# A change to a kernel

A Trainium2 kernel in raw Bass. Each change is traced through the code before it is run; then its result is given, and at the end why.

## The inputs

From the reference program:

~~~python
D_MODEL = 1024
BATCH = 1
SEQ = 512
DEPTH = 2
D_MIX = D_MODEL
W_CONV = D_MIX // 4
W_GLA = D_MIX // 4
W_MLA = D_MIX // 4
W_CFM = D_MIX // 4
SC_WIDTH = 3
GLA_HEADS = 4
GLA_DV = W_GLA // GLA_HEADS
GLA_DK = GLA_DV // 2
GLA_LOWRANK = 16
GLA_TAU = 16.0
GLA_CHUNK = 64
MLA_HEADS = 4
MLA_V_DIM = W_MLA // MLA_HEADS
MLA_NOPE = 64
MLA_ROPE = 32
MLA_Q_RANK = 256
MLA_KV_RANK = 128
ROPE_BASE = 10000.0
Q_BLOCK = 128
CFM_WIDTH = 31
D_FF = 2816
FFN_CONV_WIDTH = 3
DN_ALPHA = (2.0 * DEPTH) ** 0.25
DN_BETA = (8.0 * DEPTH) ** -0.25
EPS = 1e-5
SPLIT_SIZES = (
    W_CONV, W_CONV, W_CONV,
    GLA_HEADS * GLA_DK, GLA_HEADS * GLA_DK, W_GLA, W_GLA,
    GLA_LOWRANK, GLA_LOWRANK,
    MLA_Q_RANK, MLA_KV_RANK, MLA_ROPE,
    2 * W_CFM,
)
D_IN = sum(SPLIT_SIZES)
DEPTH_2 = 1
CTX_LEN = 256
GRID_W = 64
MIX_W = 2 * D_MODEL
SSD_HEADDIM = 64
SSD_W = 3 * MIX_W // 4
SSD_HEADS = SSD_W // SSD_HEADDIM
SSD_GROUPS = 4
SSD_HPG = SSD_HEADS // SSD_GROUPS
SSD_STATE = 128
def setup_inputs(seed=0):
    out = dict(first_inputs(seed))
    for name, value in second_inputs(seed + 1).items():
        if name != "x":
            out[name + "_2"] = value
    return out
def setup_inputs(seed=0):
    import zlib
    import numpy as np
    out = dict(_drawn_inputs(seed))
    spreads = {}
    factors = {'b_gla_a': 8.0,
     'g_gla_head': 6.704,
     'g_mla_q': 6.305,
     'g_mla_kv': 4.272,
     'g_cfm_ln': 5.17,
     'b_cfm_ln': 4.92,
     'g_branch': 3.417,
     'ctx_2': 7.158,
     'c_ctx_2': 8.0,
     'b_mod_2': 2.88,
     'norm1_w_2': 5.312,
     'norm2_w_2': 3.384,
     'conv_b_2': 21.996,
     'd_skip_2': 35.232,
     'ssd_norm_w_2': 6.205,
     'pool_scale_2': 2.799,
     'router_b_2': 6.975,
     'b1_2': 24.877,
     'b2_2': 64.0,
     'final_norm_w_2': 8.148}
    for name, (base, spread) in spreads.items():
        noise = np.random.default_rng([zlib.crc32(name.encode()), seed]).standard_normal(out[name].shape)
        drawn = base * np.exp(spread * noise) if base else spread * noise
        out[name] = jnp.asarray(drawn.astype(out[name].dtype))
    for name, factor in factors.items():
        out[name] = (out[name] * factor).astype(out[name].dtype)
    return out
~~~

## The kernel

This version passes the check below. Parts that the changes do not touch are left out, as marked.

~~~python
from contextlib import ExitStack
import numpy as np
import concourse.bass as bass
from concourse import mybir
P = 128
T = 512
TB = T // P
D = 1024
KD = D // P
DEPTH = 2
D_FF = 2816
KF = D_FF // P
HEADS = 4
# ... lines 14 to 18 left out
SUB = 16
# ... lines 20 to 35 left out
GW = HPG * HEAD_W
# ... lines 37 to 53 left out
TILE = 1024
# ... lines 55 to 72 left out
def offsets(spec, start=0):
    out, at = {}, start
# ... lines 75 to 84 left out
PROJ = ["a0", "a1", "gate0", "gate1", "misc", "ckv", "cq0", "cq1", "q", "k",
        "b0", "b1", "c0", "c1", "h0", "h1", "gg0", "gg1"]
SLOT = {n: i for i, n in enumerate(PROJ)}
class Count:
    def __init__(self, key, found, prefix=()):
        self.key, self.found, self.prefix, self.n = key, found, prefix, 0
    def note(self, *name):
        self.found[self.prefix + name] = (self.key, self.n)
# ... lines 93 to 101 left out
def build(nc, io, marks, found):
    with ExitStack() as ctx:
# ... lines 104 to 107 left out
        pe_done, act_done, dve_done = sem("pe_done"), sem("act_done"), sem("dve_done")
# ... lines 109 to 125 left out
        s_used = sem("weight_tile_used")
# ... lines 127 to 134 left out
        hT = sb("hT", [P, KD, T])
        x_at = -(-nc.sbuf_base // 32) * 32
        xT = sb("xT", [P, KD, T])
        sq = sb("sq", [P, KD, T])
# ... lines 139 to 153 left out
        def col(l, name, i=0):
            a = COMMON_AT[name][0] if l is None else at_ + l * LAYER_N + LAYER_AT[name][0]
            return cols[:, a + i:a + i + 1]
# ... lines 157 to 169 left out
        proj = rows(len(PROJ))
# ... lines 171 to 228 left out
        def squares(width):
            if width == T:
                return sq[:]
            return sq[:, 0:KD * width // T, :].rearrange("p k t -> p (k t)").rearrange("p (k t) -> p k t", t=width)
# ... lines 233 to 277 left out
        def when(*name):
            return marks[name][1] if marks is not None else 1
        def reached(*name):
            return (sems[marks[name][0]], marks[name][1]) if marks is not None else (pe_done, 1)
# ... lines 282 to 293 left out
        def _(sp):
            sp.dma_start(consts[:], io["consts"]).then_inc(s_in, 16)
            sp.dma_start(cols[:], io["cols"]).then_inc(s_in, 16)
            sp.dma_start(xT[:], io["x"].rearrange("p (k t) -> p k t", t=T)).then_inc(s_in, 16)
# ... lines 298 to 308 left out
            def load(e, t, signal, count):
                if t < 2 * KD:
                    src = io["w1"][bass.ds(e * KD + t % KD, 1)].rearrange("a p n -> p (a n)")
                    src = src[:, t // KD * TILE:(t // KD + 1) * TILE]
                else:
                    src = io["w2"][bass.ds(e * KD + t - 2 * KD, 1)].rearrange("a p n -> p (a n)")
                sp.wait_ge(signal, count)
                sp.dma_start(ring[:, t % RING, :], src).then_inc(s_tile[t % RING], 16)
# ... lines 317 to 337 left out
            sp.dma_start(io["out"].rearrange("p (k t) -> p k t", t=T), xT[:]).then_inc(s_out, 16)
            sp.wait_ge(s_out, 16)
        @block.gpsimd
        def _(pool):
# ... lines 342 to 349 left out
            for half in range(2):
                for at, name, n in ((0, "b1", 2 * D), (2 * D, "b2", D)):
                    pool.dma_start(biases_raw[half * 32:half * 32 + 32, at:at + n], io[name]).then_inc(s_bias, 16)
# ... lines 353 to 436 left out
        def _(pe):
            did = Count("pe", found)
            state = {"job": 0, "tile": 0, "pending": 0, "stream": 0, "mod": 0}
            holder = [None] * 8
            def bank(*name):
                b = state["job"] % 8
                state["job"] += 1
                if holder[b] is not None:
                    pe.wait_ge(*reached("free", *holder[b]))
                holder[b] = name
                found[("bank",) + name] = ("bank", b)
                return banks[b]
            def mm(out, l, r, start, stop, *full):
                ins = nc.tensor.matmul(out, l, r, start=start, stop=stop)
                if full:
                    ins.then_inc(pe_done, did.up(("full",) + full))
                elif state["pending"]:
                    ins.then_inc(s_used, state["pending"])
                    state["pending"] = 0
            def loaded(index):
                n = state["tile"]
                state["tile"] += 1
# ... lines 459 to 461 left out
            def tile():
                if state["stream"] == MOD_AT:
                    state["stream"] += 6 * KD
                state["stream"] += 1
                return loaded(state["stream"] - 1)
            def modulation(part):
                out = bank("mod", part)
                first, n = MOD_PARTS[part]
                assert state["mod"] == first
                pe.wait_ge(act_done, when("csil"))
                for m in range(n):
                    w = loaded(MOD_AT + first + m).rearrange("p (k m) -> p k m", m=P)
                    for k in range(KD):
                        mm(out[:, 2 * m:2 * m + 2], w[:, k, :], csil[:, 2 * k:2 * k + 2], k == 0, k == KD - 1,
                           *(("mod", part) if (m, k) == (n - 1, KD - 1) else ()))
                    used()
# ... lines 478 to 508 stand in the diff
                chunks(("kswap", l), lambda k: w[:, k, 32:128], lambda k: hT[:, k, :], KD, 96)
                used()
                for name in PROJ[5:10]:
                    project(("proj", l, name))
                w0 = tile().rearrange("p (k m) -> p k m", m=MIX)
                w1 = tile().rearrange("p (k m) -> p k m", m=MIX)
                for b in range(TB):
                    out = bank("gv", l, b)
                    for k in range(KD):
                        mm(out[:, 0:MIX], hT[:, k, b * P:(b + 1) * P], (w0 if k < 4 else w1)[:, k % 4, :],
                           k == 0, k == KD - 1, *(("gv", l, b) if k == KD - 1 else ()))
                used(2)
                for name in PROJ[10:]:
                    project(("proj", l, name))
                wq = tile().rearrange("p (k n) -> p k n", k=2)
                wkv = tile()
# ... lines 525 to 530 stand in the diff
                for b in range(TB):
                    mm(bank("mv", l, b)[:, 0:MIX], ckv[:, b * P:(b + 1) * P], wkv[:, MIX:2 * MIX], True, True,
                       "mv", l, b)
                pe.wait_ge(dve_done, when("normed", ("q", l), 1))
                for h in range(HEADS):
                    chunks(("qh", l, h), lambda k: wq[:, k, h * P:h * P + 96], lambda k: cq[:, k, :], 2, 96)
                    chunks(("qswap", l, h), lambda k: wq[:, k, h * P + 32:h * P + P], lambda k: cq[:, k, :], 2, 96)
                for d in range(2):
                    chunks(("la", l, d), lambda k: wkv[0:32, 2 * MIX + d * P:2 * MIX + (d + 1) * P],
                           lambda k: proj[0:32, SLOT["misc"], :], 1)
                used(2)
                def scores(i):
                    pe.wait_ge(dve_done, when("query", l, i // TB))
                    chunks(("score", l, i), lambda k: qc[0:96, i // TB, i % TB * P:(i % TB + 1) * P],
                           lambda k: kc[0:96, i // TB, :], 1)
                def values(name, vals, probs_of, h):
                    o = DV * (h % 2)
                    out = bank(*name)
                    for s in range(TB):
                        mm(out[o:o + DV, :], vals[:, s, h * DV:(h + 1) * DV], probs_of(s), s == 0, s == TB - 1,
# ... lines 551 to 555 left out
                for i in range(HEADS * TB):
# ... lines 557 to 559 left out
                    out = bank("turn", l, i)
# ... lines 561 to 567 left out
                for j in range(TB):
                    modulation(("gla", l, j))
                    for d in range(2):
                        pe.wait_ge(dve_done, when("kdec", l, j, d))
                        out = bank("gdiag", l, j, d)
                        for i in range(NSUB):
                            mm(out[:, i * 64:(i + 1) * 64], kdec[:, d, i, :], qdiag[:, d, j, i * 64:(i + 1) * 64],
# ... lines 575 to 578 left out
                    for h in range(HEADS):
                        out = bank("goff", l, j, h)
                        hp = slice(DK * h, DK * (h + 1))
                        if j > 0:
                            mm(out[:, 0:j * P], khat[hp, 1, j % 2, :], qhat[hp, 1, j % 2, 0:j * P], True, True,
                               *(("goff", l, j, h) if j == TB - 1 else ()))
# ... lines 585 to 590 stand in the diff
                for c in range(2):
                    norm(("gla", l, c), sq, c, 1, const("heads64"), center=False)
                modulation(("cfm", l))
                norm(("cfm", l), proj, 0, 2, ones_mix)
                for b in range(4):
                    norm(("branch", l, b), sq, 2 * b, 2, ones_mix, center=False)
                for b in range(4):
                    pe.wait_ge(dve_done, when("normed", ("branch", l, b), 1))
                for m in range(KD):
# ... lines 600 to 609 stand in the diff
                    for k in range(KF):
                        if k % 8 == 0:
                            w = tile().rearrange("p (k m) -> p k m", m=P)
                        if m == 0:
                            pe.wait_ge(dve_done, when("act_ff", l, k))
                        mm(out[:], w[:, k % 8, :], act_ff[:, k, :], k == 0, k == KF - 1,
# ... lines 616 to 621 stand in the diff
            norm(("x1",), None, 0, KD, ones_d, center=False)
            for k in range(KD):
                pe.wait_ge(act_done, when("norm_out", ("ctx1",), k))
                pe.wait_ge(act_done, when("norm_out", ("x1",), k))
            def turn(c):
                for kind, n, src in (("x", TB, conv_x[:, c % 2] if c < XC else b_t[:, c - XC]),
                                     ("c", CB, conv_c[:, c % 2])):
                    pe.wait_ge(act_done, when("conv_out", kind, c))
                    out = bank("tok", kind, c)
                    for b in range(n):
                        ins = nc.tensor.transpose(out[:, b * P:(b + 1) * P], src[:, b * P:(b + 1) * P], ident)
                    ins.then_inc(pe_done, did.up(("full", "tok", kind, c)))
            w = tile().rearrange("p (k m) -> p k m", m=P)
            out = bank("dt")
            for b in range(NB):
                src, o = (xT, b * P) if b < TB else (hc, (b - TB) * P)
                for k in range(KD):
                    mm(out[:, b * DT_W:(b + 1) * DT_W], src[:, k, o:o + P], w[:, k, 0:DT_W], k == 0, k == KD - 1,
                       *(("dt",) if (b, k) == (NB - 1, KD - 1) else ()))
            used()
            for c in range(XC + 2 * GROUPS):
                w = tile().rearrange("p (k m) -> p k m", m=P)
                chunks(("chan", "x", c), lambda k: w[:, k, :], lambda k: xT[:, k, :], KD)
                if c < XC + GROUPS:
                    chunks(("chan", "c", c), lambda k: w[:, k, :], lambda k: hc[:, k, :], KD, width=CTX)
# ... lines 647 to 658 left out
            for s, (d, kind, b) in enumerate(SCAN):
                if kind == "x":
# ... lines 661 to 678 left out
                    for g in range(GROUPS):
                        if g == 0:
                            pe.wait_ge(dve_done, when("state", SCAN_PREV[s]))
# ... lines 682 to 689 left out
                for g in range(GROUPS):
                    src = (btok if kind == "x" else bctx)[:, b, g * P:(g + 1) * P]
# ... lines 692 to 700 left out
            for g in range(4):
                w = tile().rearrange("p (k m) -> p k m", m=P)
                chunks(("pool", g), lambda k: w[:, k, :], lambda k: xT[:, k, :], KD)
                used()
            w = tile()
            for g in range(4):
                pe.wait_ge(dve_done, when("pooled", g))
                mm(bank("poolw", g)[:], w[:, g * P:(g + 1) * P], pooled[:, g % 2, :], True, True, "poolw", g)
# ... lines 709 to 711 left out
            for c in range(XC):
                out = bank("yt", c)
# ... lines 714 to 716 left out
            for m in range(KD):
                out = bank("out2", m)
                for k in range(XC + 4):
# ... lines 720 to 722 left out
                        pe.wait_ge(act_done, when("mixed", k))
                    mm(out[:], w[:, k % 8, :], mixed[:, k, :], k == 0, k == XC + 3,
# ... lines 725 to 737 stand in the diff
            for b in range(TB):
                for half in range(2):
                    out = bank("h2t", b, half)
                    for k in range(4):
                        ins = nc.tensor.transpose(out[:, k * P:(k + 1) * P],
                                                  xT[:, half * 4 + k, b * P:(b + 1) * P], ident)
                    ins.then_inc(pe_done, did.up(("full", "h2t", b, half)))
            pe.wait_ge(dve_done, when("chosen"))
            out = bank("rank")
            for b in range(TB + 1):
                for c in range(min(b + 1, TB)):
                    mm(out[:, b * EXPERTS:(b + 1) * EXPERTS], const("before") if c == b else ones, chosen[:, c, :],
                       c == 0, c == min(b, TB - 1), *(("rank",) if (b, c) == (TB, TB - 1) else ()))
            n_tiles = io["wstream"].shape[0]
            while state["stream"] < n_tiles:
                tile()
                used()
            for b in range(8):
                if holder[b] is not None:
                    pe.wait_ge(*reached("free", *holder[b]))
                    holder[b] = None
            nc.tensor.matmul(banks[0][:, 0:2], ident, ident[:, 0:2], start=True, stop=True)\
              .then_inc(s_used, state["pending"])
# ... lines 761 to 839 left out
            for m in range(KD):
                out = bank("sums", m)
# ... lines 842 to 844 left out
            norm(("final",), None, 0, KD, ones_d, center=False)
        @block.scalar
        def _(act):
            did = Count("act", found)
            norms = []
            def deviation(tag, eps="eps", width=T, scale=1.0):
                if len(norms) >= 2:
                    act.wait_ge(dve_done, when("normed_all", norms[-2]))
                out = rstd[:, len(norms) % 2, 0:width]
                norms.append(tag)
                act.wait_ge(pe_done, when("full", "var", tag))
                act.wait_ge(act_done, did.n)
# ... lines 857 to 883 stand in the diff
                    act.wait_ge(act_done, did.n)
                    nc.scalar.activation(proj[:, SLOT[name], :], bank_of("proj", l, name)[:], func,
                        **kw).then_inc(act_done, did.up(("free", "proj", l, name), ("proj", l, name)))
                keep("a0"), keep("a1"), keep("gate0", ACT.Sigmoid), keep("gate1", ACT.Sigmoid)
                keep("misc")
                for i, name in enumerate(("ckv", "cq0", "cq1")):
                    tag, k = (("kv", l), 0) if i == 0 else (("q", l), i - 1)
                    act.wait_ge(pe_done, when("full", "proj", l, name))
                    act.wait_ge(act_done, did.n)
                    nc.scalar.activation(sq[:, i, :], bank_of("proj", l, name)[:], ACT.Square).then_inc(act_done,
                        did.up(("square", tag, k)))
                    keep(name)
                act.wait_ge(pe_done, when("full", "proj", l, "q"))
                act.wait_ge(act_done, did.n)
                nc.scalar.activation(proj[:, SLOT["q"], :], bank_of("proj", l, "q")[:], ACT.Copy,
                    scale=DK ** -0.5).then_inc(act_done, did.up(("free", "proj", l, "q"), ("proj", l, "q")))
# ... lines 900 to 905 left out
                for name in PROJ[10:16]:
# ... lines 907 to 963 left out
                for j in range(TB):
# ... lines 965 to 986 left out
                    for h in range(HEADS):
                        act.wait_ge(pe_done, when("full", "goff", l, j, h))
                        src = bank_of("goff", l, j, h)
# ... lines 990 to 999 left out
                for h in range(HEADS):
                    o = DV * (h % 2)
                    act.wait_ge(pe_done, when("full", "yb", l, h))
                    src = bank_of("yb", l, h)
                    act.wait_ge(act_done, did.n)
                    nc.scalar.activation(proj[o:o + DV, SLOT["b0"] + h // 2, :], src[o:o + DV, :],
                        ACT.Copy).then_inc(act_done, did.up(("free", "yb", l, h)))
                act.wait_ge(act_done, did.n)
                for c in range(2):
                    act.wait_ge(act_done, did.n)
                    nc.scalar.activation(sq[:, c, :], proj[:, SLOT["b0"] + c, :], ACT.Square).then_inc(act_done,
# ... lines 1011 to 1015 left out
                for b, ready in enumerate((("ya", l), ("yb_gated", l), None, None)):
                    if ready:
                        act.wait_ge(dve_done, when(*ready))
                    else:
                        act.wait_ge(act_done, did.n)
                    for k in range(2):
                        act.wait_ge(act_done, did.n)
                        nc.scalar.activation(sq[:, 2 * b + k, :], y[:, 2 * b + k, :], ACT.Square).then_inc(act_done,
# ... lines 1024 to 1051 left out
            for tag, src, width in ((("ctx1",), hc, CTX), (("x1",), hT, T)):
                if width == T:
                    act.wait_ge(pe_done, when("full", "var", ("ctx1",)))
                for k in range(KD):
                    act.wait_ge(act_done, did.n)
                    nc.scalar.activation(squares(width)[:, k, :], src[:, k, :], ACT.Square).then_inc(act_done,
# ... lines 1058 to 1072 left out
            def to_tokens(c):
                for kind, n, xd, bd in (("x", TB, xtok, btok), ("c", CB, xctx, bctx)):
                    dst, o = (xd, c * P) if c < XC else (bd, (c - XC) * P)
                    act.wait_ge(pe_done, when("full", "tok", kind, c))
# ... lines 1077 to 1081 left out
            for c in range(XC + 2 * GROUPS):
                for kind, pad, width in (("x", pad_x, T), ("c", pad_c, CTX)):
                    if kind == "c" and c >= XC + GROUPS:
                        continue
                    if c >= 2:
                        act.wait_ge(dve_done, when("conv", kind, c - 2))
                    act.wait_ge(pe_done, when("full", "chan", kind, c))
                    act.wait_ge(act_done, did.n)
                    nc.scalar.activation(pad[:, c % 2, 2:width + 2], bank_of("chan", kind, c)[:, 0:width],
                        ACT.Copy).then_inc(act_done, did.up(("free", "chan", kind, c), ("chan_kept", kind, c)))
# ... lines 1092 to 1100 left out
            nc.scalar.activation(dt[:], dt[:], ACT.Ln, bias=const("ones")[:, 0:1]).then_inc(act_done,
# ... lines 1102 to 1143 left out
            for b in range(TB):
                act.wait_ge(dve_done, when("gated", (SSD_W // 512 - 1) * TB + b))
                act.wait_ge(act_done, did.n)
                nc.scalar.activation(sq[:, 0:3, :].rearrange("p k t -> p (k t)"), ytok[:, b, :], ACT.Square,
# ... lines 1148 to 1165 left out
            for c in range(XC):
                act.wait_ge(pe_done, when("full", "yt", c))
# ... lines 1168 to 1176 stand in the diff
            shifted(("x2",), xT, xT, KD, lambda k: modv[:, 3 * KD + k, 0:1])
            for b in range(TB):
# ... lines 1179 to 1197 left out
            act.wait_ge(dve_done, when("normed_all", ("x2",)))
# ... lines 1199 to 1253 left out
            for k in range(KD):
                act.wait_ge(dve_done, when("summed", k))
                nc.scalar.activation(sq[:, k, :], hT[:, k, :], ACT.Square).then_inc(act_done, did.up(("square",
# ... lines 1257 to 1259 left out
        def _(dve):
            did = Count("dve", found)
            norms = []
            def modulated(part):
                first, n = MOD_PARTS[part]
                dve.wait_ge(pe_done, when("full", "mod", part))
                nc.vector.tensor_tensor(modv[:, first:first + n, :],
                    bank_of("mod", part)[:, 0:2 * n].rearrange("p (m c) -> p m c", c=2),
                    col2("b_mod", first, n).unsqueeze(2).to_broadcast([P, n, 2]), ALU.add).then_inc(dve_done,
                    did.up(("free", "mod", part)))
            def inverse(tag, width=T):
                out = rstd[:, len(norms) % 2, 0:width]
# ... lines 1272 to 1274 left out
                dve.wait_ge(dve_done, did.n)
                return out
# ... lines 1277 to 1284 stand in the diff
                if ("mean", tag) in MOD_PARTS:
# ... lines 1286 to 1292 stand in the diff
                if ("var", tag) in MOD_PARTS:
                    modulated(("var", tag))
# ... lines 1295 to 1306 left out
            nc.vector.memset(padc[:], 0.0).then_inc(dve_done, did.up(("zeros",)))
            nc.vector.memset(pads[:], 0.0).then_inc(dve_done, did.up())
# ... lines 1309 to 1315 stand in the diff
            dve.wait_ge(dve_done, did.n)
            for out, shift in ((sin_t, 0.0), (cos_t, 0.25)):
# ... lines 1318 to 1342 left out
                dve.wait_ge(dve_done, did.n)
            dve.wait_ge(act_done, when("sines"))
# ... lines 1345 to 1353 stand in the diff
                for c in range(2):
                    dve.wait_ge(act_done, when("proj", l, f"gate{c}"))
                    dve.wait_ge(dve_done, did.n)
                    nc.vector.tensor_tensor(padc[:, c, 15:T + 15], proj[:, SLOT["a0"] + c, :], proj[:,
                        SLOT["gate0"] + c, :], ALU.mult).then_inc(dve_done, did.up())
                dve.wait_ge(dve_done, did.n)
                conv([proj[:, SLOT["a0"] + c, :] for c in range(2)], lambda c: padc[:, c], CFM_TAPS,
                     lambda c, j: col(l, "cfm_w", c * CFM_TAPS + j))
                did.note("norm_in", ("cfm", l))
                dve.wait_ge(act_done, when("proj", l, "misc"))
                dve.wait_ge(dve_done, did.n)
                nc.vector.tensor_tensor(turned[q, 0, :], proj[q, SLOT["misc"], :], cos_t[q, :],
# ... lines 1366 to 1375 left out
                for c in range(2):
                    dve.wait_ge(act_done, when("proj", l, f"h{c}"))
                    dve.wait_ge(dve_done, did.n)
                    nc.vector.tensor_tensor(pads[:, c, 1:T + 1], proj[:, SLOT["c0"] + c, :], proj[:, SLOT["h0"] + c,
                        :], ALU.mult).then_inc(dve_done, did.up())
                dve.wait_ge(dve_done, did.n)
                conv([y[:, c, :] for c in range(2)], lambda c: pads[:, c], 3, lambda c, j: col(l, "sc_w", c * 3 + j))
                dve.wait_ge(dve_done, did.n)
                for c in range(2):
                    dve.wait_ge(dve_done, did.n)
                    nc.vector.tensor_tensor(y[:, c, :], y[:, c, :], proj[:, SLOT["b0"] + c, :],
                        ALU.mult).then_inc(dve_done, did.up(("ya", l)))
# ... lines 1388 to 1393 stand in the diff
                    dve.wait_ge(dve_done, did.n)
                    nc.vector.tensor_tensor(turned[q, 0, :], src[q, :], cos_t[q, :], ALU.mult).then_inc(dve_done,
                        did.up())
                    nc.vector.tensor_copy(qc[0:NOPE, h, :], src[0:NOPE, :]).then_inc(dve_done, did.up(("free", "qh",
# ... lines 1398 to 1406 left out
                for d in range(2):
                    dve.wait_ge(pe_done, when("full", "la", l, d))
                    dve.wait_ge(dve_done, did.n)
                    nc.vector.tensor_scalar(z_la[:, d, :], bank_of("la", l, d)[:], col(l, "gla_b", d), None,
# ... lines 1411 to 1465 left out
                for j in range(TB):
# ... lines 1467 to 1473 left out
                    for d in range(2):
                        if 0 < (TB - 1 - j, j)[d]:
# ... lines 1476 to 1481 left out
                            nc.vector.tensor_tensor(qhat[:, d, j % 2, t0:t1], qhat[:, d, j % 2, t0:t1], proj[:,
                                SLOT["q"], t0:t1], ALU.mult).then_inc(dve_done, did.up(("qhat", l, j, d)))
                    modulated(("gla", l, j))
                    for d, mask in enumerate((const("upto"), const("after"))):
                        dve.wait_ge(pe_done, when("full", "gdiag", l, j, d))
                        src = bank_of("gdiag", l, j, d)[:].rearrange("p (i h t) -> p h i t", h=HEADS, t=SUB)
                        m = mask.rearrange("p (i t) -> p i t", t=SUB).unsqueeze(1).to_broadcast([P, HEADS, NSUB, SUB])
                        dve.wait_ge(dve_done, did.n)
                        nc.vector.tensor_tensor(dtmp[:, d].rearrange("p (h i t) -> p h i t", h=HEADS, t=SUB), src, m,
                            ALU.mult).then_inc(dve_done, did.up(("free", "gdiag", l, j, d)))
                    dve.wait_ge(dve_done, did.n)
                    for g, am in enumerate((amat01, amat23)):
# ... lines 1494 to 1496 left out
                            g * MIX:(g + 1) * MIX].rearrange("p (h t) -> p h t", h=2), ALU.add).then_inc(dve_done,
                            did.up())
# ... lines 1499 to 1504 stand in the diff
                    nc.vector.scalar_tensor_tensor(out=o, in0=o, scalar=col(l, "gla_head_g", c), in1=inverse(("gla",
                        l, c)), op0=ALU.mult, op1=ALU.mult).then_inc(dve_done, did.up(("normed_all", ("gla", l, c))))
                    dve.wait_ge(dve_done, did.n)
                    dve.wait_ge(dve_done, did.n)
                    nc.vector.tensor_tensor(y[:, 2 + c, :], o, proj[:, SLOT["gg0"] + c, :],
                        ALU.mult).then_inc(dve_done, did.up(("yb_gated", l)))
                centre(("cfm", l), proj, 2)
                modulated(("cfm", l))
                scaled(("cfm", l), proj, proj, 2, lambda k: col(l, "cfm_g", k))
                dve.wait_ge(act_done, when("norm_out", ("cfm", l), 1))
                for b in range(4):
                    scaled(("branch", l, b), yn[:, 2 * b:2 * b + 2, :], y[:, 2 * b:2 * b + 2, :], 2,
                           lambda k: col(l, "branch_g", 2 * b + k))
                for m in range(KD):
                    dve.wait_ge(pe_done, when("full", "mix", l, m))
# ... lines 1520 to 1526 stand in the diff
                dve.wait_ge(pe_done, when("full", "mix", l, KD - 1))
                nc.vector.memset(ubuf[:, :, 0:1], 0.0).then_inc(dve_done, did.up())
                nc.vector.memset(ubuf[:, :, T + 1:T + 2], 0.0).then_inc(dve_done, did.up(("pads_ff", l)))
                for c in range(KF):
                    for v in range(2):
# ... lines 1532 to 1535 left out
                        w = lambda j: col(l, "ffn_w", (v * KF + c) * FFN_TAPS + j)
# ... lines 1537 to 1554 left out
                for m in range(KD):
                    dve.wait_ge(pe_done, when("full", "down", l, m))
# ... lines 1557 to 1563 stand in the diff
            for i, (section, which, name) in enumerate(((1, 1, "norm1_w"), (1, 0, "norm1_w"), (4, 0, "norm2_w"))):
                dve.wait_ge(dve_done, did.n)
                nc.vector.scalar_tensor_tensor(out=gains[:, i, :], in0=modv[:, section * KD:(section + 1) * KD,
                    which], scalar=1.0, in1=col2(name, 0, KD), op0=ALU.add, op1=ALU.mult).then_inc(dve_done,
                    did.up())
# ... lines 1569 to 1575 stand in the diff
            nc.vector.memset(padc[:], 0.0).then_inc(dve_done, did.up())
            nc.vector.memset(pads[:], 0.0).then_inc(dve_done, did.up(("pads2",)))
            rms_scaled(("ctx1",), hc, hc, lambda k: gains[:, 0, k:k + 1], CTX)
            rms_scaled(("x1",), xT, hT, lambda k: gains[:, 1, k:k + 1])
# ... lines 1580 to 1588 left out
            def convolve(c):
                kinds = [("x", pad_x, conv_x, T), ("c", pad_c, conv_c, CTX)][:2 if c < XC + GROUPS else 1]
                for kind, pad, dst, width in kinds:
                    dve.wait_ge(act_done, when("chan_kept", kind, c))
# ... lines 1593 to 1632 left out
            for s, (d, kind, b) in enumerate(SCAN):
# ... lines 1634 to 1704 left out
                for g in range(GROUPS):
                    st = states[:, d, g * GW:(g + 1) * GW]
                    dve.wait_ge(pe_done, when("full", "st", s, g))
                    src = bank_of("st", s, g)[:, 0:GW]
                    if first:
                        dve.wait_ge(dve_done, did.n)
                        nc.vector.tensor_copy(st, src).then_inc(dve_done, did.up(("free", "st", s, g), ("state", s)))
                    else:
                        dve.wait_ge(dve_done, did.n)
                        nc.vector.tensor_tensor(st, st, src, ALU.add).then_inc(dve_done, did.up(("free", "st", s, g),
# ... lines 1715 to 1756 left out
            for m in range(KD):
                dve.wait_ge(pe_done, when("full", "out2", m))
# ... lines 1759 to 1765 stand in the diff
            nc.vector.memset(logits[:, :, EXPERTS:], NO_LOGIT).then_inc(dve_done, did.up())
            nc.vector.memset(sought[:, :, TOP_K:], NO_LOGIT).then_inc(dve_done, did.up())
# ... lines 1768 to 1803 left out
            src = bank_of("rank")
# ... lines 1805 to 1930 left out
            for m in range(KD):
                dve.wait_ge(pe_done, when("full", "sums", m))
                nc.vector.scalar_tensor_tensor(out=hT[:, m, :], in0=bank_of("sums", m), scalar=modv[:, 5 * KD + m, 0:1],
                    in1=hT[:, m, :], op0=ALU.mult, op1=ALU.add).then_inc(dve_done, did.up(("summed", m),
                    ("free", "sums", m)))
            rms_scaled(("final",), xT, hT, lambda k: col2("final_w", k))
# ... lines 1937 to 1948 stand in the diff
        first += n
    assert first == 6 * KD, first
# ... lines 1951 to 1981 left out
def layer_tiles(inp, l):
    w = inp["w_in"][l]
    zeros = lambda n: np.zeros((D, n), w.dtype)
    cut, at = {}, 0
# ... lines 1986 to 1999 left out
    up = np.zeros((P, 512), w.dtype)
# ... lines 2001 to 2055 left out
def kernel(**inputs):
# ... lines 2057 to 2059 left out
    def program(marks):
        nc = _bacc.Bacc("TRN2", target_bir_lowering=False, num_devices=1)
        io = {n: nc.dram_tensor(f"in_{n}", a.shape, mybir.dt.from_np(a.dtype), kind="ExternalInput").ap()
              for n, a in arrays.items()}
        io["out"] = nc.dram_tensor("out_h", (P, KD * T), F32, kind="ExternalOutput").ap()
# ... lines 2065 to 2071 left out
~~~

## The check

Each version is built for the chip and then run in the instruction-level simulator with its race detector on. The run must end, and the outputs must be finite and agree with the reference within bounds. A version can fail by a data race, a semaphore race, a deadlock, NaN or inf, wrong values, a read of memory that it has not written, or a refusal by the build. The simulator fills memory that was never written with NaN and refuses most reads of bytes that still belong to an earlier tile.

## Change 1, to the kernel above

~~~diff
--- before.py
+++ after.py
@@ -478,31 +478,37 @@
                 state["mod"] += n
             def used(n=1):
                 state["pending"] += n
-            def chunks(name, lhs, rhs, n, m=P, width=T):
+            def chunks(name, lhs, rhs, n, m=P, width=T, ready=None):
                 out = bank(*name)
                 for k in range(n):
+                    if ready:
+                        pe.wait_ge(*reached(*ready, k))
                     mm(out[0:m, 0:width], lhs(k), rhs(k), k == 0, k == n - 1, *(name if k == n - 1 else ()))
             def norm(tag, src, at, n, ones, center=True, width=T):
-                if center:
+                if center and tag[0] in ("in", "cfm"):
                     pe.wait_ge(dve_done, when("norm_in", tag))
                     chunks(("mean", tag), lambda k: ones, lambda k: src[:, k, :], n)
                 if ("mean", tag) in MOD_PARTS:
                     modulation(("mean", tag))
-                for k in range(n):
-                    pe.wait_ge(act_done, when("square", tag, k))
-                chunks(("var", tag), lambda k: ones, lambda k: squares(width)[:, at + k, :], n, width=width)
+                chunks(("var", tag), lambda k: ones, lambda k: squares(width)[:, at + k, :], n, width=width,
+                       ready=("square", tag))
                 if ("var", tag) in MOD_PARTS:
                     modulation(("var", tag))
-            def project(name):
+            def running(kind, tag, src, k, ready):
+                if k == 0:
+                    state[kind] = bank(kind, tag)
+                pe.wait_ge(*reached(*ready, k))
+                mm(state[kind][:], ones_d, src[:, k, :], k == 0, k == KD - 1, *((kind, tag) if k == KD - 1 else ()))
+            def project(name, ready=None):
                 w = tile().rearrange("p (k m) -> p k m", m=P)
-                chunks(name, lambda k: w[:, k, :], lambda k: hT[:, k, :], KD)
+                chunks(name, lambda k: w[:, k, :], lambda k: hT[:, k, :], KD, ready=ready)
                 used()
             pe.wait_ge(s_in, 16 * 5)
             ident, ones, ones_mix, ones_d = const("ident"), const("ones"), const("ones_mix"), const("ones_d")
             norm(("in",), xT, 0, KD, ones_d)
             for l in range(DEPTH):
-                pe.wait_ge(act_done, when("norm_out", ("in",) if l == 0 else ("ln2", l - 1), KD - 1))
-                for name in PROJ[:4]:
+                project(("proj", l, PROJ[0]), ready=("norm_out", ("in",) if l == 0 else ("ln2", l - 1)))
+                for name in PROJ[1:4]:
                     project(("proj", l, name))
                 w = tile().rearrange("p (k m) -> p k m", m=P)
                 chunks(("proj", l, "misc"), lambda k: w[:, k, :], lambda k: hT[:, k, :], KD)
@@ -525,6 +531,7 @@
                 norm(("kv", l), sq, 0, 1, ones, center=False)
                 norm(("q", l), sq, 1, 2, ones_mix, center=False)
                 ckv, cq = proj[:, SLOT["ckv"], :], proj[:, SLOT["cq0"]:SLOT["cq0"] + 2, :]
+                modulation(("kv", l))
                 pe.wait_ge(dve_done, when("normed", ("kv", l), 0))
                 for h in range(HEADS):
                     chunks(("knope", l, h), lambda k: wkv[:, h * NOPE:(h + 1) * NOPE], lambda k: ckv, 1, NOPE)
@@ -585,6 +592,7 @@
                         if j < TB - 1:
                             mm(out[:, (j + 1) * P:T], khat[hp, 0, j % 2, :], qhat[hp, 0, j % 2, (j + 1) * P:T],
                                True, True, "goff", l, j, h)
+                modulation(("yb", l))
                 pe.wait_ge(dve_done, when("amat", l))
                 for h in range(HEADS):
                     values(("yb", l, h), vtok, lambda s: amat(h)[:, s, :], h)
@@ -600,10 +608,12 @@
                     w = tile().rearrange("p (k m) -> p k m", m=P)
                     chunks(("mix", l, m), lambda k: w[:, k, :], lambda k: yn[:, k, :], KD)
                     used()
+                    if m > 0:
+                        running("mean", ("ln1", l), xT, m - 1, ("norm_in", ("ln1", l)))
+                running("mean", ("ln1", l), xT, KD - 1, ("norm_in", ("ln1", l)))
                 norm(("ln1", l), xT, 0, KD, ones_d)
-                pe.wait_ge(act_done, when("norm_out", ("ln1", l), KD - 1))
                 for c in range(KF):
-                    project(("up", l, c, 0))
+                    project(("up", l, c, 0), ready=("norm_out", ("ln1", l)) if c == 0 else None)
                     project(("up", l, c, 1))
                 for m in range(KD):
                     out = bank("down", l, m)
@@ -616,6 +626,9 @@
                            *(("down", l, m) if k == KF - 1 else ()))
                         if k % 8 == 7 or k == KF - 1:
                             used()
+                    if m > 0:
+                        running("mean", ("ln2", l), xT, m - 1, ("norm_in", ("ln2", l)))
+                running("mean", ("ln2", l), xT, KD - 1, ("norm_in", ("ln2", l)))
                 norm(("ln2", l), xT, 0, KD, ones_d)
             assert state["mod"] == 6 * KD
             norm(("ctx1",), None, 0, KD, ones_d, center=False, width=CTX)
@@ -725,13 +738,15 @@
                        *(("out2", m) if k == XC + 3 else ()))
                     if k % 8 == 7:
                         used()
-            norm(("x2",), None, 0, KD, ones_d, center=False)
-            for k in range(KD):
-                pe.wait_ge(act_done, when("norm_out", ("x2",), k))
+                if m > 0:
+                    running("var", ("x2",), sq, m - 1, ("square", ("x2",)))
+            running("var", ("x2",), sq, KD - 1, ("square", ("x2",)))
             w = tile().rearrange("p (k m) -> p k m", m=P)
             out = bank("router")
             for b in range(TB):
                 for k in range(KD):
+                    if b == 0:
+                        pe.wait_ge(act_done, when("norm_out", ("x2",), k))
                     mm(out[:, b * EXPERTS:(b + 1) * EXPERTS], xT[:, k, b * P:(b + 1) * P], w[:, k, 0:EXPERTS],
                        k == 0, k == KD - 1, *(("router",) if (b, k) == (TB - 1, KD - 1) else ()))
             used()
@@ -857,27 +872,27 @@
                 nc.scalar.activation(out, bank_of("var", tag)[:, 0:width], ACT.Sqrt, bias=const(eps),
                     scale=scale).then_inc(act_done, did.up(("free", "var", tag), ("deviation", tag)))
             def layer_norm(tag, src, n):
+                act.wait_ge(act_done, did.n)
                 for k in range(n):
                     act.wait_ge(dve_done, when("centred", tag, k))
-                    act.wait_ge(act_done, did.n)
                     nc.scalar.activation(sq[:, k, :], src[:, k, :], ACT.Square).then_inc(act_done, did.up(("square",
                         tag, k)))
                 deviation(tag)
             def shifted(tag, src, dst, n, bcol, func=ACT.Identity):
+                act.wait_ge(act_done, did.n)
                 for k in range(n):
                     act.wait_ge(dve_done, when("normed", tag, k))
-                    act.wait_ge(act_done, did.n)
                     nc.scalar.activation(dst[:, k, :], src[:, k, :], func, bias=bcol(k)).then_inc(act_done,
                         did.up(("norm_out", tag, k)))
             act.wait_ge(s_in, 16 * 5)
             nc.scalar.activation(csil[:], col2("cond", 0, 16), ACT.Silu).then_inc(act_done, did.up(("csil",)))
+            layer_norm(("in",), xT, KD)
+            shifted(("in",), xT, hT, KD, lambda k: col(None, "ln_in_b", k))
             act.wait_ge(dve_done, when("angles"))
             act.wait_ge(act_done, did.n)
             nc.scalar.activation(sin_t[64:96, :], sin_t[64:96, :], ACT.Sin).then_inc(act_done, did.up())
             act.wait_ge(act_done, did.n)
             nc.scalar.activation(cos_t[64:96, :], cos_t[64:96, :], ACT.Sin).then_inc(act_done, did.up(("sines",)))
-            layer_norm(("in",), xT, KD)
-            shifted(("in",), xT, hT, KD, lambda k: col(None, "ln_in_b", k))
             for l in range(DEPTH):
                 def keep(name, func=ACT.Copy, **kw):
                     act.wait_ge(pe_done, when("full", "proj", l, name))
@@ -1168,9 +1183,8 @@
                 act.wait_ge(act_done, did.n)
                 nc.scalar.activation(mixed[:, c, :], bank_of("yt", c)[:], ACT.Copy, scale=col2("ssd_norm_w",
                     c)).then_inc(act_done, did.up(("free", "yt", c), ("mixed", c)))
-            act.wait_ge(dve_done, when("mixer_out"))
             for k in range(KD):
-                act.wait_ge(act_done, did.n)
+                act.wait_ge(dve_done, when("mixer_out", k))
                 nc.scalar.activation(sq[:, k, :], hT[:, k, :], ACT.Square).then_inc(act_done, did.up(("square",
                     ("x2",), k)))
             deviation(("x2",), "eps2")
@@ -1277,8 +1291,8 @@
             def centre(tag, src, n):
                 dve.wait_ge(pe_done, when("full", "mean", tag))
                 mean = bank_of("mean", tag)
+                dve.wait_ge(dve_done, did.n)
                 for k in range(n):
-                    dve.wait_ge(dve_done, did.n)
                     nc.vector.tensor_tensor(src[:, k, :], src[:, k, :], mean[:], ALU.subtract).then_inc(dve_done,
                         did.up(("centred", tag, k), *([("free", "mean", tag)] if k == n - 1 else [])))
             def scaled(tag, dst, src, n, gcol):
@@ -1286,7 +1300,6 @@
                     modulated(("mean", tag))
                 inv = inverse(tag)
                 for k in range(n):
-                    dve.wait_ge(dve_done, did.n)
                     nc.vector.scalar_tensor_tensor(out=dst[:, k, :], in0=src[:, k, :], scalar=gcol(k), in1=inv,
                         op0=ALU.mult, op1=ALU.mult).then_inc(dve_done, did.up(("normed", tag, k), *([("normed_all",
                         tag)] if k == n - 1 else [])))
@@ -1309,7 +1322,10 @@
             dve.wait_ge(s_in, 16 * 5)
             q = slice(64, 96)
             ang, turns = score[q, 0, :], score[q, 1, :]
+            did.note("norm_in", ("in",))
             nc.vector.tensor_copy(ang, pos_i[q, :]).then_inc(dve_done, did.up())
+            centre(("in",), xT, KD)
+            scaled(("in",), xT, xT, KD, lambda k: col(None, "ln_in_g", k))
             dve.wait_ge(dve_done, did.n)
             dve.wait_ge(dve_done, did.n)
             nc.vector.tensor_scalar(ang, ang, const("inv_freq")[q, :], None, ALU.mult).then_inc(dve_done, did.up())
@@ -1345,9 +1361,6 @@
             dve.wait_ge(dve_done, did.n)
             nc.vector.tensor_scalar(sin_t[q, :], sin_t[q, :], const("sin_sign")[q, :], None,
                 ALU.mult).then_inc(dve_done, did.up())
-            did.note("norm_in", ("in",))
-            centre(("in",), xT, KD)
-            scaled(("in",), xT, xT, KD, lambda k: col(None, "ln_in_g", k))
             for l in range(DEPTH):
                 dve.wait_ge(s_zero, 16)
                 dve.wait_ge(s_put, 16)
@@ -1388,6 +1401,7 @@
                 ckv, cq = proj[:, SLOT["ckv"]:SLOT["ckv"] + 1, :], proj[:, SLOT["cq0"]:SLOT["cq0"] + 2, :]
                 scaled(("kv", l), ckv, ckv, 1, lambda k: col(l, "mla_kv_g"))
                 scaled(("q", l), cq, cq, 2, lambda k: col(l, "mla_q_g", k))
+                modulated(("kv", l))
                 for h in range(HEADS):
                     dve.wait_ge(pe_done, when("full", "qh", l, h))
                     src = bank_of("qh", l, h)
@@ -1499,6 +1513,7 @@
                     dve.wait_ge(dve_done, did.n)
                 dve.wait_ge(act_done, when("amat_off", l))
                 nc.vector.memset(negmax[:, 0:1], 0.0).then_inc(dve_done, did.up(("amat", l)))
+                modulated(("yb", l))
                 for c in range(2):
                     o = proj[:, SLOT["b0"] + c, :]
                     dve.wait_ge(dve_done, did.n)
@@ -1520,7 +1535,7 @@
                     dve.wait_ge(dve_done, did.n)
                     nc.vector.scalar_tensor_tensor(out=xT[:, m, :], in0=hT[:, m, :], scalar=ALPHA, in1=bank_of("mix",
                         l, m)[:], op0=ALU.mult, op1=ALU.add).then_inc(dve_done, did.up(("free", "mix", l, m),
-                        ("norm_in", ("ln1", l))))
+                        ("norm_in", ("ln1", l), m)))
                 dve.wait_ge(dve_done, did.n)
                 centre(("ln1", l), xT, KD)
                 scaled(("ln1", l), xT, xT, KD, lambda k: col(l, "ln1_g", k))
@@ -1557,7 +1572,7 @@
                     dve.wait_ge(dve_done, did.n)
                     nc.vector.scalar_tensor_tensor(out=xT[:, m, :], in0=hT[:, m, :], scalar=ALPHA,
                         in1=bank_of("down", l, m)[:], op0=ALU.mult, op1=ALU.add).then_inc(dve_done, did.up(("free",
-                        "down", l, m), ("norm_in", ("ln2", l))))
+                        "down", l, m), ("norm_in", ("ln2", l), m)))
                 dve.wait_ge(dve_done, did.n)
                 centre(("ln2", l), xT, KD)
                 scaled(("ln2", l), xT, xT, KD, lambda k: col(l, "ln2_g", k))
@@ -1569,7 +1584,6 @@
             def rms_scaled(tag, dst, src, gain, width=T):
                 inv = inverse(tag, width)
                 for k in range(KD):
-                    dve.wait_ge(dve_done, did.n)
                     nc.vector.scalar_tensor_tensor(out=dst[:, k, :], in0=src[:, k, :], scalar=gain(k), in1=inv,
                         op0=ALU.mult, op1=ALU.mult).then_inc(dve_done, did.up(("normed", tag, k), *([("normed_all",
                         tag)] if k == KD - 1 else [])))
@@ -1759,7 +1773,7 @@
                 dve.wait_ge(dve_done, did.n)
                 nc.vector.scalar_tensor_tensor(out=hT[:, m, :], in0=bank_of("out2", m)[:], scalar=modv[:, 2 * KD + m,
                     0:1], in1=hT[:, m, :], op0=ALU.mult, op1=ALU.add).then_inc(dve_done, did.up(("free", "out2", m),
-                    ("mixer_out",)))
+                    ("mixer_out", m)))
             rms_scaled(("x2",), xT, hT, lambda k: gains[:, 2, k:k + 1])
             dve.wait_ge(pe_done, when("full", "out2", KD - 1))
             dve.wait_ge(dve_done, did.n)
@@ -1937,12 +1951,12 @@
 MOD_AT = DEPTH * (len(PROJ) + 4 + KD + 2 * KF + -(-KF // 8) * KD)
 MOD_PARTS = {}
 def _mod_parts():
-    spots = [(("mean", ("in",)), 3), (("var", ("in",)), 5)]
+    spots = []
     for l in range(DEPTH):
-        spots += [(("gla", l, j), n) for j, n in enumerate((4, 2, 2, 2))]
-        spots += [(("cfm", l), 2)]
-        for name in ("ln1", "ln2"):
-            spots += [(("mean", (name, l)), 2), (("var", (name, l)), 2)]
+        spots += [(("kv", l), 4)]
+        spots += [(("gla", l, j), n) for j, n in enumerate((8, 1, 1, 1))]
+        spots += [(("yb", l), 3), (("cfm", l), 4)]
+        spots += [(("var", (name, l)), 1) for name in ("ln1", "ln2")]
     first = 0
     for part, n in spots:
         MOD_PARTS[part] = (first, n)
~~~

### Trace

1. The diff in order.
- `chunks` gains `ready`, a PE wait before each k. `norm` skips the mean except for "in" and "cfm". New `running` accumulates a mean or var on PE into a held bank; `project` gains `ready`.
- PE gains `modulation(("kv", l))` (ring tiles, a bank, `s_used`) and `modulation(("yb", l))`.
- Mix, down and out2 loops gain `running` calls; the router waits per k.
- ACT: `layer_norm` and `shifted` wait on `act_done` once; "in" norm moves before the sines; x2 squares wait on `mixer_out, k`.
- DVE: `centre`, `scaled` and `rms_scaled` lose inner waits; "in" norm moves earlier; `modulated` is added for kv and yb; `norm_in` and `mixer_out` are named per m.
- `_mod_parts` is redistributed.

2. Does the new part table add up and keep one order? Per layer 4 + 8+1+1+1 + 3 + 4 + 1+1 = 24, and two layers give 48 = 6*KD. PE calls kv, gla 0..3, yb, cfm, var ln1, var ln2. DVE calls `modulated` in the same order, with the var parts inside `scaled`. `assert state["mod"] == first` holds at each part. The largest part writes `out[:, 0:16]`, far inside a bank.

3. Do the removed DVE waits expose rstd or xT? `scaled` calls `inv = inverse(tag)`, whose last lines are `dve.wait_ge(dve_done, did.n)` and `return out`. That wait covers rstd and all earlier DVE writes; trips k = 0, 3, 7 then touch disjoint `[:, k, :]`. `centre` has the wait before the loop, and its trips are disjoint too. The Trainium skill warns that the VectorE drain does not make a same-engine read-after-write safe, but no trip reads an earlier trip's output. Closed.

4. Do the ACT loops lose an order? `layer_norm` squares slices k into `sq[:, k, :]` from centred xT; `deviation` then waits on `did.n`. For x2 there is no leading `act_done` wait, while an earlier ACT op wrote `sq[:, 0:3, :]`. The `mixed` copies in between each wait `act.wait_ge(act_done, did.n)`, and that covers the scratch write. hT slice k is ordered by `mixer_out, k`. Whether `mixed` shares bytes with sq stands in left-out lines.

5. Does the moved "in" norm make a cycle? DVE: copy to ang, centre (needs PE mean), scaled (needs ACT deviation). ACT: csil, squares, deviation, shifted, then sines. PE: mean, var, then the projection. DVE reaches "angles" only after `scaled`, and ACT asks for it only after `shifted`, whose `normed` marks come from `scaled`. No cycle.

6. Do the held banks of `running` collide or deadlock? Call mix 0 bank b. Mix 1 is b+1, mean b+2, mix 2..7 are b+3..b+8, var b+9, and the var modulation b+10, which is bank b+2 again. `bank` waits there for free "mean", which `centre` gives after its last slice; var's own squares already need those slices. After mix 1 trip 0 runs with start, waiting on norm_in 0, which follows full mix 0. The last trip, 7, comes after the loop and carries `full`. Out2 has the same layout with the square of m-1. The bank is not shared, so start clears nobody else's bits. Names match: ("full", "var", ("x2",)) is what `deviation` awaits.

7. What does `modulation(("kv", l))` do to the weight ring? The neighbouring PE lines are, in order:
- `wq = tile()...`, `wkv = tile()`;
- the norms of kv and q;
- the new `modulation(("kv", l))`;
- knope and mv, reading wkv;
- qh and qswap, reading wq; la, reading wkv;
- `used(2)`.

So two tiles are held unread while four others are taken and given back. Let wq be tile N and wkv N+1 in load order; the modulation tiles are N+2..N+5 through `loaded`, which advances the same `state["tile"]`.

8. Does the release name the tile? `used` is only `state["pending"] += n`, and `mm` does `ins.then_inc(s_used, state["pending"])`. s_used is thus a bare total. Before wq every earlier tile is released, so the total comes to N. The var chunk of q has n = 2, and its first matmul, not full, flushes anything pending. Inside the modulation, the `used()` after tile N+2 rides on the k = 0 matmul of N+3, that of N+3 on N+4, that of N+4 on N+5. The total becomes N+3 with wq and wkv still to be read. The fourth stays pending through the knope and mv matmuls (all full) and is flushed by the first qh matmul: N+4.

9. What does the loader make of N+3? A slot is `t % RING`, and a tile that reuses slot N % RING needs tile N released, a total of N+1; reuse of wkv's slot needs N+2. The exact main-stream wait on SP is left out, but the total carries no identity, and nothing printed in `used` records which tile it returns. Could a longer ring close it? A longer ring only changes which later tile lands in the slot, since reuse is still measured by the count. Only unprinted slack of three tiles or more would close it. Before this change modulations stood where no tile was held: those of the "in" norm before the first `tile()`, gla after `used(2)`, cfm after values, ln1 and ln2 after the last `used()`. In the gv block w0 and w1 are held with no release between, so there the plain count was sound.

10. Following it: after the modulation PE stops at `pe.wait_ge(dve_done, when("normed", ("kv", l), 0))` and later at `normed` for q. SP meanwhile may start DMAs into both slots on totals N+1 and N+2. The later reads `wkv[:, h * NOPE:(h + 1) * NOPE]` and `wq[:, k, h * P:h * P + 96]` have no wait on those DMAs: their `loaded` wait was met by the old contents. DMA writes and PE reads of the same SBUF bytes are unordered, in layer 0 already.

11. The yb modulation: after la's `used(2)` the printed j loop takes no weight tile except inside its own modulations, so none is held; DVE's `modulated(("yb", l))` follows `amat`, which PE awaits only after issuing the modulation. No cycle. `ready=` in `project` waits on norm_out slice by slice, and the later projections follow the last of them.

12. Weighing: parts, banks, names and engine waits hold. The kv modulation placed between `tile()` and `used(2)` returns ring credits out of order, so the loader is allowed to overwrite wq and wkv before their reads. The forecast is an unordered DMA write against PE reads, reported as a data race ahead of any wrong values; the unseen SP wait is the remaining doubt.

Verdict before the run: it fails with a data race (chance of passing: 22 in 100).

### Result

The version failed with a data race.

~~~text
RaceCondition: Single-core race (core 0)
READ(sb_ring) without proper synchronization with prior op WRITE(sb_ring) that updates weight_slot5_loaded to 64, but this READ only waited on weight_slot5_loaded >= 48. The prior op is SDMA packets on HWDGE queue of SP (qSPDynamicHW) engines 0,1,2,3,4,5,6,7,8,9,10,11,12,13,14,15 (#35 on engine 0).
Prior Instruction I-131 :  SP DMACopy wait:S[weight_tile_used]>=22 out=[dt.float32@sb_ring_set+5120:[[8192, 128], [1, 1024]]] in=[dt.float32@in_wstream_set+26607616:[[1024, 128], [1, 1024]]] queue=qSPDynamicHW mode=Copy oob_is_err=True cce_op=AluOpType.bypass single_packet=False ant_dge_precooked=True  update:S[weight_slot5_loaded]+=16
Current Instruction I-1764 :  PE Matmult wait:S[act_done]>=41 out=[dt.float32@bank2_set:[[1024, 64], [1, 512]]] in=[dt.float32@sb_work_set+2560:[[26016, 128], [1, 512]], dt.float32@sb_ring_set+5120:[[8192, 128], [1, 64]]] start_tensor_calc=True stop_tensor_calc=True tile_size=(128, 64) tile_position=(0, 0)  update:S[pe_done]++1
~~~

## Trying a fix

Steps 7 to 10 found this. Counting fixes N = 20: `wkv` is tile 21, slot 5, loaded at 48. DMA I-131 brings tile 29 there on `weight_tile_used` 22, a total the modulation's own releases reach; Matmult I-1764 is knope's read of `wkv`.

~~~diff
--- before.py
+++ after.py
@@ -527,10 +527,10 @@
                 for name in PROJ[10:]:
                     project(("proj", l, name))
-                wq = tile().rearrange("p (k n) -> p k n", k=2)
-                wkv = tile()
                 norm(("kv", l), sq, 0, 1, ones, center=False)
                 norm(("q", l), sq, 1, 2, ones_mix, center=False)
                 ckv, cq = proj[:, SLOT["ckv"], :], proj[:, SLOT["cq0"]:SLOT["cq0"] + 2, :]
                 modulation(("kv", l))
+                wq = tile().rearrange("p (k n) -> p k n", k=2)
+                wkv = tile()
                 pe.wait_ge(dve_done, when("normed", ("kv", l), 0))
                 for h in range(HEADS):
~~~

The modulation now takes tiles 20 to 23 and returns them before `wq` and `wkv` become 24 and 25, so the total again counts tiles in order. Banks and their waits keep their places. The load order must follow the calls of `loaded`, which likely holds. The larger doubt is a hidden second fault: the early x2 squares write `sq` during out2, and a buffer in left-out lines may share its bytes. Chance of passing: 74 in 100.

The patched version passed the check.

The run confirms that taking `wq` and `wkv` after the modulation cures the fault; it was not run on a chip. Nothing the change set out to do is given up. The forecast's "returns them before" is false for tile 23: its release stays pending until the first `qh` matmul, though still in order. That the load order follows `loaded` was a guess at left-out lines. No other printed place holds a tile across a modulation.

## Why change 1 failed

The rule comes from the code: a release total without identity is sound only if it cannot reach the count that reloads a slot while that slot's tile is still to be read. With no slack in the loader's wait, tiles must be returned in the order taken. Before the change, no printed block that returned later tiles stood between a `tile()` and its `used`, so that order held by placement alone. A chip is exposed too: the Trainium skill's page "Trainium Architecture — The Big Picture" has the engines synchronise only through semaphores, and SP's wait for 22 is met by the modulation's own releases, so nothing holds the DMA's write back until PE has read `wkv`.

The trace in hindsight. The forecast of a data race was right. Steps 8 and 9 decided it, and both totals hold: the one reached and the one that the slot of `wkv` needs.

Step 9 is false in "Only unprinted slack of three tiles or more would close it". Slack of three asks N+4 for the slot of `wq`, and step 8's own N+4 arrives on the first `qh` matmul, with further reads of `wq` to come; four would be needed.

Step 9 rested on the left-out SP wait. The message settles that doubt: eight slots, load 29, wait 22, no slack. Step 4's question whether `mixed` shares bytes with `sq` rested on left-out lines; the patched version keeps the early squares and the check accepted it.

To carry over. When a change puts a block that takes and returns ring tiles between another tile's `tile()` and its `used()`, check whether the release semaphore is a bare count, and compare the total reached with the total at which the held tile's slot is reloaded.
